# A change to a kernel

A Trainium2 kernel in raw Bass. Each change is traced through the code before it is run; then its result is given, and at the end why.

## The inputs

From the reference program:

~~~python
D_MODEL = 1024
BATCH = 1
SEQ = 1024
DEPTH = 1
CTX_LEN = 256
GRID_W = 64
ROPE_BASE = 10000.0
NORM_EPS = 1e-6
DA_HEADS = 4
DA_QK_DIM = 64
DA_V_DIM = 2 * DA_QK_DIM
DA_WIDTH = DA_HEADS * DA_V_DIM
Q_BLOCK = 128
GLA_HEADS = 4
GLA_K_DIM = 64
GLA_V_DIM = 128
GLA_WIDTH = GLA_HEADS * GLA_V_DIM
GLA_GATE_RANK = 16
GLA_GATE_TAU = 16.0
GLA_CHUNK = 64
MIX_WIDTH = DA_WIDTH + GLA_WIDTH
IN_PROJ_SIZES = (DA_HEADS * 2 * DA_QK_DIM, DA_HEADS * 2 * DA_QK_DIM, DA_WIDTH,
                 GLA_HEADS * GLA_K_DIM, GLA_HEADS * GLA_K_DIM, GLA_WIDTH, GLA_WIDTH,
                 GLA_GATE_RANK, GLA_GATE_RANK)
IN_PROJ_DIM = sum(IN_PROJ_SIZES)
N_GROUPS = 4
EXPERTS_PER_GROUP = 8
N_EXPERTS = N_GROUPS * EXPERTS_PER_GROUP
TOP_K = 2
EXPERT_HIDDEN = 512
DISPATCH_BLOCK = 128
D_RNN = 1024
RNN_BLOCKS = 8
RNN_BLOCK_W = D_RNN // RNN_BLOCKS
CONV_W = 4
LRU_C = 8.0
N_HEADS = 8
QK_NOPE = 128
QK_ROPE = 64
QK_DIM = QK_NOPE + QK_ROPE
V_DIM = 128
Q_LORA = 256
KV_LORA = 256
def setup_inputs(seed=0):
    out = dict(first_inputs(seed))
    for name, value in second_inputs(seed + 1).items():
        if name != "x":
            out[name + "_2"] = value
    return out
def setup_inputs(seed=0):
    import zlib
    import numpy as np
    out = dict(_drawn_inputs(seed))
    spreads = {}
    factors = {'norm_mix_g': 3.309,
     'norm_ffn_g': 3.288,
     'da_lambda': 6.051,
     'da_subln_g': 3.209,
     'gla_gate_b': 2.945,
     'gla_norm_g': 5.729,
     'router_group_b': 8.0,
     'router_expert_b': 4.739,
     'lru_ba_2': 46.541,
     'lru_bx_2': 33.235,
     'q_norm_g_2': 4.217,
     'qk_norm_q_g_2': 3.609,
     'qk_norm_k_g_2': 4.458,
     'router_bg_2': 13.088,
     'router_be_2': 4.722}
    for name, (base, spread) in spreads.items():
        noise = np.random.default_rng([zlib.crc32(name.encode()), seed]).standard_normal(out[name].shape)
        drawn = base * np.exp(spread * noise) if base else spread * noise
        out[name] = jnp.asarray(drawn.astype(out[name].dtype))
    for name, factor in factors.items():
        out[name] = (out[name] * factor).astype(out[name].dtype)
    return out
~~~

## The kernel

This version passes the check below. Parts that the changes do not touch are left out, as marked.

~~~python
from contextlib import ExitStack
import numpy as np
import concourse.bass as bass
from concourse import mybir
P = 128
F32 = mybir.dt.float32
F32R = mybir.dt.float32r
I32 = mybir.dt.int32
U32 = mybir.dt.uint32
ALU = mybir.AluOpType
ACT = mybir.ActivationFunctionType
AX_X = mybir.AxisListType.X
BANK = 512
D = 1024
KD = D // P
T = 1024
TT = T // P
EPS = 1e-6
class Chain:
    def __init__(self, eng, sem):
        self.eng, self.sem, self.n, self.base = eng, sem, 0, 0
    def mark(self, ins):
        ins.then_inc(self.sem, 1)
        self.n += 1
# ... lines 25 to 32 left out
    def __init__(self, nc, ctx):
        self.nc, self.ctx, self.stage_sems = nc, ctx, []
        self.first, self.early = ExitStack(), ExitStack()
    def sem(self, name):
        s = self.nc.alloc_semaphore(name)
        self.stage_sems.append(s)
        return s
# ... lines 40 to 43 left out
    def keep(self, name, shape, dt=F32):
        return self.ctx.enter_context(self.nc.sbuf_tensor(name, shape, dt))
    def keep_early(self, name, shape, dt=F32):
        return self.early.enter_context(self.nc.sbuf_tensor(name, shape, dt))
    def keep_first(self, name, shape, dt=F32):
# ... lines 49 to 51 left out
    core.ident = core.keep("ident", [P, P])
    core.eps = core.keep("eps", [P, 1])
    core.ones = core.keep("ones", [P, P])
    core.chunk_incl = core.keep("chunk_incl", [P, P])
    core.chunk_suffix = core.keep("chunk_suffix", [P, P])
    core.before = core.keep("before", [P, P])
    core.causal = core.keep("causal", [P, P])
# ... lines 59 to 69 left out
    at, n = {}, 0
    for label, r in rows:
        at[label] = slice(n, n + r.shape[0])
# ... lines 73 to 117 left out
        sb = lambda name, shape: ctx.enter_context(nc.sbuf_tensor("open_" + name, shape, F32))
# ... lines 119 to 121 left out
        sums = sb("sums", [P, RUN])
# ... lines 123 to 125 left out
        ps = ctx.enter_context(nc.psum_tensor("open_ps", [P, BANKS, BANK], F32))
# ... lines 127 to 131 left out
        row = lambda c: xt[0:1, c // 2, row_cols(c)]
# ... lines 133 to 346 left out
def pair(core, ctx, name, shape, side="left"):
    return [ctx.enter_context(core.nc.sbuf_tensor(f"{name}_{part}", shape, F32R, side=side)) for part in ("high", "low")]
class Joined:
    def __init__(self, parts, each):
        self.parts, self.each = parts, each
# ... lines 352 to 360 left out
        last = nc.tensor.matmul(dst, a_high, b_high, start=False, stop=(k == len(terms) - 1))
# ... lines 362 to 364 left out
def linear(core, name, h, kc, tokens, w, out, features_first, n_slabs, tail=0, S=512):
    nc = core.nc
    assert n_slabs % 2 == 0
    per = (S // P) * (tokens // BANK) if features_first else tokens // P
    BUF = 4
# ... lines 370 to 381 left out
    copied = [core.sem(f"{name}_copied_act"), core.sem(f"{name}_copied_dve")]
# ... lines 383 to 390 left out
        ps = ctx.enter_context(nc.psum_tensor(f"{name}_ps", [P, BUF, BANK], F32))
# ... lines 392 to 534 left out
def mixer_inputs(core, inp, hT, n_ctx, w, proj, low_rank, qT, kT):
    nc = core.nc
    S, BUF, PARTS = BANK, 4, 4
    CHUNK = KD // PARTS
    KT = n_ctx + TT
# ... lines 540 to 551 left out
    blocks = [slice(t, min(t + BANK, KT * P)) for t in range(0, KT * P, BANK)]
# ... lines 553 to 562 left out
    copied = [core.sem("inproj_copied_act"), core.sem("inproj_copied_dve")]
# ... lines 564 to 567 left out
    with ExitStack() as ctx:
        sb = lambda n, sh: ctx.enter_context(nc.sbuf_tensor(f"inproj_{n}", sh, F32))
# ... lines 570 to 575 left out
        ps = ctx.enter_context(nc.psum_tensor("inproj_ps", [P, BUF, BANK], F32))
        ps_r = ctx.enter_context(nc.psum_tensor("inproj_ps_r", [P, BANK], F32))
        ps_t = ctx.enter_context(nc.psum_tensor("inproj_ps_t", [P, 2, BANK], F32))
# ... lines 579 to 581 left out
        with nc.Block(no_gpsimd_drain=True) as block:
# ... lines 583 to 597 left out
            def _(pe):
# ... lines 599 to 634 left out
                for n in range(BUF, len(items)):
# ... lines 636 to 639 left out
                    before = n - BUF
                    if before < TURNED:
                        pe.wait_ge(taken, before + 1)
                    else:
                        pe.wait_ge(copied[before % 2], copies(before) + 1)
# ... lines 645 to 649 left out
            def copy_item(eng, copy, n):
# ... lines 651 to 656 left out
                copy(stage[:, n % BUF, 0:width], ps[:, n % BUF, 0:width]).then_inc(copied[n % 2], 1)
            @block.scalar
            def _(act):
# ... lines 660 to 665 left out
                def place(n):
# ... lines 667 to 669 left out
                    nc.scalar.copy(dst, ps_t[:, n % 2].rearrange("p (h n) -> p h n", h=DA_H)).then_inc(placed, 1)
                high_slab(0)
                high_slab(1)
                for n, (s, i, cols) in enumerate(items):
                    if n == starts[s] + len(slabs[s]) // 2 and 1 <= s < len(slabs) - 1:
                        high_slab(s + 1)
                    if n == LOW_RANK_AT + 1:
# ... lines 677 to 682 left out
                        act.wait_ge(r_copied, len(blocks))
                        for j, toks in enumerate(blocks):
                            act.dma_start(low_rank[:, toks], cross[j * R:(j + 1) * R, 0:toks.stop - toks.start]).then_inc(r_stored, 16)
# ... lines 686 to 694 left out
                    if n >= TURNED:
                        act.wait_ge(copied[n % 2], copies(n) + 1)
# ... lines 697 to 700 left out
                act.wait_ge(r_stored, 16 * len(blocks))
# ... lines 702 to 746 left out
def in_projection(core, inp, proj, low_rank, mod_rows, heads, of_heads):
# ... lines 748 to 750 left out
    core.v1, core.at1 = place_columns(core, "v1", tables[0])
    core.v2, core.at2 = place_columns(core, "v2", tables[1])
    core.mods = core.keep_early("mods", [P, 2, 2 * KD])
    core.mix_scale = core.keep_early("mix_scale", [P, 2, KD])
    core.cond = core.keep_early("cond", [P, KD, LANE])
    core.pick_wide = core.keep_early("pick_wide", [P, P])
    with ExitStack() as ctx:
# ... lines 758 to 760 left out
        tiles = [(inp["ctx"][0, i * P:(i + 1) * P, :], core.mix_scale[:, 1], shift[1]) for i in range(n_ctx)]
        tiles += [(inp["x"][0, i * P:(i + 1) * P, :], core.mix_scale[:, 0], shift[0]) for i in range(TT)]
        opening(core, inp, tables, tiles, hT, mod_rows)
        qT, kT = [heads.enter_context(nc.sbuf_tensor(n, shape, F32)) for n, shape in of_heads]
        mixer_inputs(core, inp, hT, n_ctx, inp["w_in"][0], proj, low_rank, qT, kT)
# ... lines 766 to 772 stand in the diff
    CT = KT - TT
    SCALE = DA_DIM ** -0.5
    W = DA_H * 2 * DA_DIM
    with ExitStack() as ctx:
        sb = lambda n, s, d=F32: ctx.enter_context(nc.sbuf_tensor("da_" + n, s, d))
        v = sb("v", [P, KT, DA_H * DA_V])
        o = sb("o", [P, TT, DA_H, DA_V])
        lam4 = sb("lam4", [1, 4, DA_DIM])
        lam = sb("lam", [1, 8])
        neglam = sb("neglam", [P, 1])
        g = sb("g", [P, 1])
        ss = sb("head_sums", [P, 3, TT * DA_H])
        small_in = core.sem("da_small_in")
        v_in = core.sem("da_v_in")
        lam_sum, lam_exp = core.sem("da_lam_sum"), core.sem("da_lam_exp")
        lam_ready, lam_wide = core.sem("da_lam_ready"), core.sem("da_lam_wide")
        s_done = core.sem("da_scores_done")
# ... lines 790 to 793 left out
        a_copied = [core.sem("da_a_copied_act"), core.sem("da_a_copied_dve")]
# ... lines 795 to 801 left out
        GROUPS = [range(c, min(c + 4, KT)) for c in range(0, KT, 4)]
        G = len(GROUPS)
        assert G == 3
        TURN_LAG, WEIGH_LAG = 2, 3
        with ExitStack() as c2:
            s2 = lambda n, s, d=F32: c2.enter_context(nc.sbuf_tensor("da_" + n, s, d))
            p = s2("p", [P, TURN_LAG + 1, 2, NK])
            aT = s2("aT", [P, 2, KT, P])
            st = s2("st", [P, 2, 8])
            l0 = s2("l0", [P, 2, DA_H])
# ... lines 812 to 819 stand in the diff
                def _(sp):
                    sp.dma_start(lam4[:], inp["da_lambda"]).then_inc(small_in, 16)
                    sp.dma_start(g[:], inp["da_subln_g"].rearrange("o p -> p o")).then_inc(small_in, 16)
                    sp.dma_start(v[:], proj[:, 2 * W:3 * W].rearrange("(t p) n -> p t n", p=P)).then_inc(v_in, 16)
                    sp.wait_ge(zero_ready, 1)
                    for rows in beyond_rows:
# ... lines 826 to 852 stand in the diff
                            pe.wait_ge(a_copied[1], u + 1)
                        else:
                            pe.wait_ge(a_copied[0], 2 * u + (1 if gi == 0 else 2))
# ... lines 856 to 867 stand in the diff
                        t, h = u // DA_H, u % DA_H
                        if gi == 0 and h == 0 and t >= 1:
                            pe.wait_ge(o_read, t)
                        if u == 0 and gi == 0:
                            pe.wait_ge(v_in, 16)
                        copied(u, gi)
                        for c in GROUPS[gi]:
                            last = nc.tensor.matmul(ps_o[:, h, :], aT[:, u % 2, c, :],
                                                    v[:, c, h * DA_V:(h + 1) * DA_V],
                                                    start=(c == 0), stop=(c == KT - 1))
                        if gi == G - 1:
                            last.then_inc(o_done, 1)
                    for n in range(U + WEIGH_LAG):
                        if n < U:
# ... lines 882 to 888 stand in the diff
                            turn_group(n - TURN_LAG, 0)
                        if weighing:
# ... lines 891 to 898 left out
                def copy_turned(eng, copy, which, u, gi):
                    group = GROUPS[gi]
                    eng.wait_ge(a_turned, u * G + gi + 1)
# ... lines 902 to 908 stand in the diff
                        act.wait_ge(o_read, t + 1)
                        if t >= 1:
# ... lines 911 to 916 left out
                    nc.scalar.activation(lam[:, 2:4], lam[:, 0:2], ACT.Exp).then_inc(lam_exp, 1)
                    for n in range(U + TURN_LAG):
# ... lines 919 to 923 left out
                        if n < U:
                            t, h = n // DA_H, n % DA_H
                            if n >= TURN_LAG + 1:
                                act.wait_ge(a_turned, (n - TURN_LAG) * G)
# ... lines 928 to 938 left out
                def _(dve):
# ... lines 940 to 960 left out
                    dve.wait_ge(small_in, 32)
# ... lines 962 to 965 left out
                    for n in range(U + WEIGH_LAG):
# ... lines 967 to 969 left out
                        if n == 0:
                            dve.wait_ge(lam_exp, 1)
                            ch.link(V.tensor_tensor(lam[:, 4:5], lam[:, 3:4], lam[:, 2:3], ALU.subtract))
# ... lines 973 to 979 stand in the diff
                        if n >= WEIGH_LAG and (n - WEIGH_LAG) % DA_H == DA_H - 1:
                            read_results((n - WEIGH_LAG) // DA_H)
# ... lines 982 to 984 left out
        turn_normed(core, "da_mix", o, ss, g, mix)
# ... lines 986 to 993 left out
        ps = ctx.enter_context(nc.psum_tensor(f"{name}_ps", [P, 3, BANK], F32))
# ... lines 995 to 1031 left out
def rope_tables():
    n_freq, grid = 16, 64
    inv = np.power(np.float32(10000.0), -np.arange(n_freq, dtype=np.float32) / n_freq).astype(np.float32)
    tok = np.arange(T)
    pos = np.stack([tok // grid, tok % grid], -1).astype(np.float32)
    ang = (pos[:, :, None] * inv).astype(np.float32).reshape(T, 2 * n_freq)
# ... lines 1038 to 1044 stand in the diff
    C0 = 3 * 512
    HK = GLA_H * GLA_K
    HV = GLA_H * GLA_V
    with ExitStack() as ctx:
        sb = lambda n, s, d=F32: ctx.enter_context(nc.sbuf_tensor("gla_" + n, s, d))
        qd = sb("q_dec", [P, TT, 2, 2, P])
        ki = sb("k_inv", [P, TT, 2, 2, P])
        state = sb("state", [P, KT, 2, 2, 2, GLA_V])
        decay = sb("decay", [P, KT, 2, 2, 2])
# ... lines 1054 to 1061 stand in the diff
        own = core.sem("gla_dve")
        acts = core.sem("gla_act")
# ... lines 1064 to 1083 left out
        gain_loaded = core.sem("ada_gain_loaded")
        ada_used, sums_copied = core.sem("ada_used"), core.sem("ada_sums_copied")
        row_done, row_scaled, row_taken = core.sem("ada_row_done"), core.sem("ada_row_scaled"), core.sem("ada_row_taken")
        row_stored = core.sem("ada_row_stored")
        with ExitStack() as c2:
# ... lines 1089 to 1097 stand in the diff
            eb = s2("eb", [P, 2, 2, 2, P])
            enb = s2("enb", [P, 2, 2, 2, P])
            ek = s2("ek", [P, 2, 2, HK])
            ke = s2("ke", [P, 2, 2, HK])
            ps_z, ps_b, ps_k, ps_q = pt("ps_z"), pt("ps_b"), pt("ps_k"), pt("ps_q")
            ps_s = c2.enter_context(nc.psum_tensor("gla_ps_s", [P, 2, 2, 2, GLA_V], F32))
            row = s2("ada_row", [1, 2, BANK])
            gain = s2("ada_gain", [1, D])
            sums = s2("ada_sums", [P, BANK])
            ps_x, ps_y = pt("ada_ps"), pt("ada_ps_row")
            STEPS = KT + 2
            loads = lambda i: 16 * (i // RING + 1)
# ... lines 1110 to 1139 stand in the diff
                        if part_at(n - 3) is not None and part_at(n - 3) + 2 < PARTS:
                            load_bias(part_at(n - 3) + 2)
                        if part_at(n - 2) is not None:
                            c = part_at(n - 2)
                            sp.wait_ge(row_taken, c + 1)
                            sp.dma_start(mod_rows[EARLY_ROWS + c // 2:EARLY_ROWS + c // 2 + 1, row_cols(c)], row[:, c % 2]) \
                                .then_inc(row_stored, 16)
                        if part_at(n - 1) == PARTS - 1:
                            sp.wait_ge(ada_used, 2 * PARTS)
# ... lines 1149 to 1160 stand in the diff
                    for c in range(PARTS):
                        for half in range(2):
# ... lines 1163 to 1167 left out
                def _(pe):
# ... lines 1169 to 1187 left out
                    def turn_qk(i):
                        pe.wait_ge(x_in[i % RING], loads(i))
# ... lines 1190 to 1216 left out
                    def sum_row(c):
                        pe.wait_ge(sums_copied, c + 1)
# ... lines 1219 to 1228 stand in the diff
                        if part_at(n - 1) is not None:
                            sum_row(part_at(n - 1))
                        if part_at(n) is not None:
                            conditions(part_at(n), 0)
                        if n >= 2:
                            if n == 2:
                                pe.wait_ge(v_in, 16)
# ... lines 1236 to 1265 left out
                def _(dve):
                    ch = Chain(dve, own)
                    V = nc.vector
                    def gate(i):
# ... lines 1270 to 1272 left out
                        V.scalar_tensor_tensor(gates[:, i % 2], ps_z[:], 0.0, az[:], ALU.min, ALU.subtract).then_inc(g_ready, 1)
                    def decayed(i):
                        b = i % 2
                        dve.wait_ge(exp_done, i + 1)
                        dve.wait_ge(x_in[i % RING], loads(i))
# ... lines 1278 to 1306 left out
                    def take_row(c):
# ... lines 1308 to 1311 left out
                        else:
                            dve.wait_ge(gain_loaded, 16)
# ... lines 1314 to 1316 left out
                            V.tensor_tensor(row[:, c % 2], row[:, c % 2], gain[:, row_cols(c)], ALU.mult).then_inc(row_taken, 1)
# ... lines 1318 to 1344 left out
        scaled, gated = core.sem("gla_scaled"), core.sem("gla_gated")
        turned = core.sem("gla_turned")
# ... lines 1347 to 1352 stand in the diff
        OB = 3
        with ExitStack() as c2:
            s2 = lambda n, s, d=F32: c2.enter_context(nc.sbuf_tensor("gla_" + n, s, d))
            sT = s2("sT", [P, 2, 2, 2, 2, P])
            o = s2("o", [P, OB, GLA_H, GLA_V])
            junk = s2("junk", [P, GLA_H, GLA_V])
# ... lines 1359 to 1361 left out
            ps_t = c2.enter_context(nc.psum_tensor("gla_ps_t", [P, 2, BANK], F32))
# ... lines 1363 to 1365 left out
            with nc.Block(no_gpsimd_drain=True) as block:
# ... lines 1367 to 1461 left out
                def _(act):
                    nc.scalar.activation(gr[:], gr[:], ACT.Silu).then_inc(silu_done, 1)
                    def root(n):
                        act.wait_ge(o_done, n + 1)
                        if n >= 1:
                            act.wait_ge(squared, n * GLA_H)
                        for h in range(GLA_H):
                            nc.scalar.activation(junk[:, h], head(n, h), ACT.Square, accum_out=st[:, n, 0, h:h + 1]).then_inc(squared, 1)
                        act.wait_ge(squared, (n + 1) * GLA_H)
# ... lines 1471 to 1491 left out
class Choice:
    def __init__(self, core, ctx, name, G, rt, side="left"):
        sb = lambda n, s, d=F32: ctx.enter_context(core.nc.sbuf_tensor(f"{name}_{n}", s, d, side=side))
        self.G, self.E = G, rt.E
        self.lg = sb("lg", [P, TT, G + rt.E])
        self.idx = sb("idx", [P, P])
        self.tok, self.own_row = sb("tok", [P, TT]), sb("own_row", [P, rt.NB])
        self.thr = sb("thr", [P, rt.steps])
        self.first, self.beyond = sb("first", [P, rt.E]), sb("beyond", [P, rt.E])
        self.gp = sb("gp", [P, TT, 8])
        self.gm, self.em = sb("gm", [P, TT, 8]), sb("em", [P, TT, 8])
        self.gi, self.ei = sb("gi", [P, TT, 8], U32), sb("ei", [P, TT, 8], U32)
        self.gif, self.eif = sb("gif", [P, TT]), sb("eif", [P, TT, 2])
        self.gsel = sb("gsel", [P, TT, G])
        self.prod = sb("prod", [P, G, EPG])
        self.ein = sb("ein", [P, TT, EPG])
        self.picks = sb("picks", [P, TT, 2, rt.E])
        self.both = sb("both", [P, TT, rt.E])
        self.earlier = sb("earlier", [P, TT + 1, rt.E])
# ... lines 1511 to 1522 left out
def residual_norm(core, name, hT, w, x, gate, out, gain, shift, rows_out, router, choice, rt, w_pair=None, late=()):
    nc = core.nc
    wg, we, bg, be = router
    G, GE = wg.shape[1], wg.shape[1] + we.shape[1]
    wv = w.rearrange("(k p) n -> p k n", p=P)
    RB, XB, HB = 3, 3, 2
    w_in = [core.sem(f"{name}_w_in{b}") for b in range(RB)]
    x_in = [core.sem(f"{name}_x_in{b}") for b in range(XB)]
    small_in = core.sem(f"{name}_small_in")
# ... lines 1532 to 1546 left out
    with ExitStack() as ctx:
        sb = lambda n, s, d=F32: ctx.enter_context(nc.sbuf_tensor(f"{name}_{n}", s, d))
# ... lines 1549 to 1556 left out
        else:
            gain_vector, gain = gain[0], sb("gain", [P, D])[:]
        ps = ctx.enter_context(nc.psum_tensor(f"{name}_ps", [P, 2, 2 * BANK], F32))
        ps_t = ctx.enter_context(nc.psum_tensor(f"{name}_ps_t", [P, 2 * BANK], F32))
# ... lines 1561 to 1777 left out
class Routing:
    def __init__(self, core, name, E, slots):
        self.E, self.slots = E, slots
        self.first_over = E * slots // P
        self.over = beyond_blocks(slots)
        self.steps = -(-(T - slots) // P)
        self.NB = self.first_over + self.over
        self.dest = core.ctx_keep(f"{name}_dest", [P, TT, 2], I32)
        self.weight = core.ctx_keep(f"{name}_weight", [P, TT, 2], F32)
        self.row_tok = core.ctx_keep(f"{name}_row_tok", [P, self.NB], I32)
        self.row_from = core.ctx_keep(f"{name}_row_from", [P, self.NB], I32)
        self.row_to = core.ctx_keep(f"{name}_row_to", [P, self.NB], I32)
        self.block_e = core.ctx_keep(f"{name}_block_e", [1, self.over], I32)
        self.used = core.ctx_keep(f"{name}_used", [1, 1], I32)
def route(core, name, choice, rt, weights):
    nc = core.nc
    E, NB = rt.E, rt.NB
    SLOTS, OVER, STEPS = rt.slots, rt.over, rt.steps
    G, lg = choice.G, choice.lg
# ... lines 1797 to 1802 left out
    with ExitStack() as ctx:
        sb = lambda n, s, d=F32: ctx.enter_context(nc.sbuf_tensor(f"{name}_{n}", s, d))
# ... lines 1805 to 1807 left out
        picks, both, earlier = choice.picks, choice.both, choice.earlier
# ... lines 1809 to 1828 left out
        ps_t = ctx.enter_context(nc.psum_tensor(f"{name}_ps_t", [P, BANK], F32))
# ... lines 1830 to 1920 left out
    def __init__(self, core, ctx, name, blocks, w_gate, w_up, w_down):
        F = w_gate.shape[2]
        self.chunk = KD // 2 * F
        self.loaded = [core.sem(f"{name}_w_loaded{b}") for b in range(self.RAW)]
        self.raw = ctx.enter_context(core.nc.sbuf_tensor(f"{name}_raw", [P, self.RAW, self.chunk], F32))
        self.x = [ctx.enter_context(core.nc.sbuf_tensor(f"{name}_x{b}", [P, D], F32)) for b in range(2)]
        self.x_cleared = core.sem(f"{name}_x_cleared")
        gate_v, up_v, down_v = (w.rearrange("e (p h k) n -> e h p (k n)", p=P, h=2) for w in (w_gate, w_up, w_down))
        self.views = [gate_v[:, 0], up_v[:, 0], gate_v[:, 1], up_v[:, 1], down_v[:, 0], down_v[:, 1]]
        self.GU, self.DN = range(4), range(4, self.PARTS)
        self.order = []
        for n in range(blocks + 1):
            if n < blocks:
                self.order += [(e, c) for c in self.GU for e in self.experts(n) if (e, c) not in self.order]
            if n >= 1:
                self.order += [(e, c) for c in self.DN for e in self.experts(n - 1) if (e, c) not in self.order]
        self.place = {part: i for i, part in enumerate(self.order)}
        self.last_block = {e: n for n in range(blocks) for e in self.experts(n)}
# ... lines 1939 to 1949 left out
    def load_first(self, sp):
        for i in range(self.EARLY):
            self.load(sp, i)
# ... lines 1953 to 1957 left out
    def __init__(self, core, ctx, name, w_gate, w_up, w_down):
        F = w_gate.shape[2]
        self.gu_loaded = [core.sem(f"{name}_gu_loaded{b}") for b in range(self.BUFS)]
        self.d_loaded = [core.sem(f"{name}_d_loaded{b}") for b in range(self.BUFS)]
        self.gu = ctx.enter_context(core.nc.sbuf_tensor(f"{name}_gu", [P, self.BUFS, 2, 2, KD, F], F32))
        self.dn = ctx.enter_context(core.nc.sbuf_tensor(f"{name}_dn", [P, self.BUFS, 2, F // P, D], F32))
        self.x = [ctx.enter_context(core.nc.sbuf_tensor(f"{name}_x{b}", [P, D], F32)) for b in range(2)]
        self.x_cleared = core.sem(f"{name}_x_cleared")
        self.views = [w.rearrange("(m e) (p k) n -> m p e (k n)", p=P, e=2) for w in (w_gate, w_up, w_down)]
# ... lines 1967 to 1973 left out
    def load_first(self, sp):
        for b in range(self.BUFS):
            self.load_gate_up(sp, b, b)
            self.load_down(sp, b, b)
# ... lines 1978 to 1984 left out
    HK = KD // 2
    raw, loaded = weights.raw, weights.loaded
    assert LANE_BLOCKS * P == LANE_EXPERTS * rt.slots and F == BANK and N % LANE_BLOCKS == 0
    sem = lambda n: core.sem(f"{name}_{n}")
# ... lines 1989 to 1999 left out
        sb = lambda n, s, d=F32: ctx.enter_context(nc.sbuf_tensor(f"{name}_{n}", s, d))
# ... lines 2001 to 2175 left out
def expert_pairs(core, name, rt, xn_rows, weights, F, y_rows):
    nc = core.nc
    KF = F // P
    E = rt.first_over
    HALF = rt.slots
    assert E % 2 == 0 and 2 * HALF == P and 2 * F == BANK
    gu, dn, gu_loaded, d_loaded = weights.gu, weights.dn, weights.gu_loaded, weights.d_loaded
    side = lambda e: slice(e * HALF, (e + 1) * HALF)
# ... lines 2184 to 2198 left out
        sb = lambda n, s, d=F32: ctx.enter_context(nc.sbuf_tensor(f"{name}_{n}", s, d))
# ... lines 2200 to 2269 left out
                    def __init__(self, it, j):
                        self.n = it * PERIOD + j
                        self.par, self.buf = j % 2, j % BUFS
                        self.half, self.turn = it * BUFS + j // 2, it * 2 + j // BUFS
# ... lines 2274 to 2411 left out
def experts_beyond(core, name, rt, xn_rows, w_gate, w_up, w_down, y_rows):
# ... lines 2413 to 2415 left out
    E = rt.E
# ... lines 2417 to 2434 left out
        sb = lambda n, s, d=F32: ctx.enter_context(nc.sbuf_tensor(f"{name}_{n}", s, d))
# ... lines 2436 to 2526 left out
    def __init__(self, core, ctx, name, x):
        self.x = x
        self.tiles = ctx.enter_context(core.nc.sbuf_tensor(f"{name}_x", [P, TT, D], F32))
        self.loaded = [core.sem(f"{name}_x_loaded{b}") for b in range(2)]
# ... lines 2531 to 2534 left out
def combine(core, name, rt, y_rows, ahead, out):
    nc = core.nc
    YB, XB = 5, 4
# ... lines 2538 to 2543 left out
        sb = lambda n, s, d=F32: ctx.enter_context(nc.sbuf_tensor(f"{name}_{n}", s, d))
# ... lines 2545 to 2589 left out
        core.ctx_keep = lambda n, s, d: ctx.enter_context(nc.sbuf_tensor(n, s, d))
        rt = Routing(core, "rt1", inp["expert_w_gate"].shape[1], SLOTS1)
        router = [inp[n][0] for n in ("router_group_w", "router_expert_w", "router_group_b", "router_expert_b")]
        G = router[0].shape[1]
# ... lines 2594 to 2621 left out
    def __init__(self, core, ctx, inp, x, w):
        sb = lambda n, s: ctx.enter_context(core.nc.sbuf_tensor(f"cn_{n}", s, F32, side="right"))
        self.gains = inp["final_norm_g"], inp["norm1_g_2"][0]
        self.x, self.w = x, w
        self.raw = sb("w_raw", [P, KD, w.shape[1]])
        self.xt = sb("x", [P, self.FIRST, D])
        self.g_final, self.g_next = sb("g_final", [P, D]), sb("g_next", [P, D])
        self.w_in, self.x_first = core.sem("cn_w_in"), core.sem("cn_x_first")
        self.g_in, self.g_next_in = core.sem("cn_g_in"), core.sem("cn_g_next_in")
# ... lines 2631 to 2635 left out
def combine_norms(core, inp, rt, y_rows, x, gate, out, uT, ahead, c_rows):
    nc = core.nc
    YB, XB, IB = 3, 3, ahead.FIRST
# ... lines 2639 to 2642 left out
    g_final, g_next, g_in, g_next_in = ahead.g_final, ahead.g_next, ahead.g_in, ahead.g_next_in
# ... lines 2644 to 2647 left out
    x_in = [core.sem(f"cn_x_in{b}") for b in range(IB)]
# ... lines 2649 to 2664 left out
        sb = lambda n, s: ctx.enter_context(nc.sbuf_tensor(f"cn_{n}", s, F32))
# ... lines 2666 to 2670 left out
        ps = ctx.enter_context(nc.psum_tensor("cn_ps", [P, 2, 2 * BANK], F32))
# ... lines 2672 to 2864 left out
def recurrent_branch(core, inp, uT, hg, gate_cols, gT):
    nc = core.nc
    v, at = core.v2, core.at2
    RB, HK = 3, KD // 2
# ... lines 2869 to 2872 left out
    g_in = core.sem("rnn_g_in")
# ... lines 2874 to 2893 left out
    with ExitStack() as ctx:
        sb = lambda n, s, d=F32: ctx.enter_context(nc.sbuf_tensor("rnn_" + n, s, d))
# ... lines 2896 to 2902 left out
        lam = sb("lam", [P, 8, KD])
        ps_x = ctx.enter_context(nc.psum_tensor("rnn_ps_x", [P, 2 * BANK], F32))
        ps_y = ctx.enter_context(nc.psum_tensor("rnn_ps_y", [P, 2 * BANK], F32))
        ps = ctx.enter_context(nc.psum_tensor("rnn_ps", [P, 2, 2 * BANK], F32))
# ... lines 2907 to 2910 left out
        with nc.Block(no_gpsimd_drain=True) as block:
# ... lines 2912 to 3027 left out
            def _(dve):
# ... lines 3029 to 3057 left out
                for c in range(ALL):
                    if c + 1 < ALL:
                        split_slab(c + 1)
                    if c < KD:
# ... lines 3062 to 3066 left out
                        for j in range(1, CONV):
                            ins = V.scalar_tensor_tensor(xc[:, b], xp[b][:, j:j + T], tap(j), xc[:, b], ALU.mult, ALU.add)
# ... lines 3069 to 3091 left out
def mla_front(core, inp, c_rows, qnT, knT, qrT, krT, vt, rq):
# ... lines 3093 to 3101 left out
    HALF = ROPE // 2
    v2, at2 = core.v2, core.at2
    sem = lambda n: core.sem(f"mf_{n}")
    small_in, gain_in, wq_in, wkv_in = sem("small_in"), sem("gain_in"), sem("wq_in"), sem("wkv_in")
# ... lines 3106 to 3118 left out
        sb = lambda n, s, d=F32: ctx.enter_context(nc.sbuf_tensor("mf_" + n, s, d))
# ... lines 3120 to 3134 left out
        ps_t = ctx.enter_context(nc.psum_tensor("mf_ps_t", [P, 2, BANK], F32))
# ... lines 3136 to 3401 left out
def mla_attention(core, name, qnT, knT, qrT, krT, v, rq):
# ... lines 3403 to 3409 left out
    sem = lambda n: core.sem(f"{name}_{n}")
# ... lines 3411 to 3413 left out
    copied = [sem("copied_act"), sem("copied_dve")]
# ... lines 3415 to 3417 left out
    with ExitStack() as ctx:
        sb = lambda n, s, d=F32: ctx.enter_context(nc.sbuf_tensor(f"{name}_{n}", s, d))
# ... lines 3420 to 3424 left out
        ps = ctx.enter_context(nc.psum_tensor(f"{name}_ps", [P, 2, 2 * BANK], F32))
        ps_t = ctx.enter_context(nc.psum_tensor(f"{name}_ps_t", [P, 2, BANK], F32))
# ... lines 3427 to 3548 left out
def merged_product(core, name, o, oT, w, aT, gT, mT):
    nc = core.nc
    wv = w.rearrange("(k p) n -> p k n", p=P)
    BUF = 2
# ... lines 3553 to 3564 left out
    with ExitStack() as ctx:
        sb = lambda n, s, d=F32: ctx.enter_context(nc.sbuf_tensor(f"{name}_{n}", s, d))
# ... lines 3567 to 3569 left out
        ps = ctx.enter_context(nc.psum_tensor(f"{name}_ps", [P, 2, 2 * BANK], F32))
        halves = [slice(h * BANK, (h + 1) * BANK) for h in range(2)]
        with nc.Block(no_gpsimd_drain=True) as block:
# ... lines 3573 to 3609 left out
            def _(act):
# ... lines 3611 to 3615 left out
                def gates(c):
# ... lines 3617 to 3665 left out
LATENT = slice(2 * D, 2 * D + 256 + 256 + ROPE)
# ... lines 3667 to 3690 left out
def second_block(core, inp, x3, s, x4, xn, y, out):
    nc = core.nc
    with ExitStack() as ctx:
        core.ctx_keep = lambda n, s, d: ctx.enter_context(nc.sbuf_tensor(n, s, d))
        rt = Routing(core, "rt2", inp["exp_w1_2"].shape[1], P // 2)
        router = [inp[n][0] for n in ("router_wg_2", "router_we_2", "router_bg_2", "router_be_2")]
        G = router[0].shape[1]
# ... lines 3698 to 3704 left out
        with ExitStack() as c2:
            ahead = RowsAhead(core, c2, "comb2", x4)
# ... lines 3707 to 3717 left out
def program(nc, inp, out):
# ... lines 3719 to 3721 left out
    with ExitStack() as ctx:
        core = Core(nc, ctx)
        proj = scratch("proj", (n_ctx + T, 6 * BANK))
        low_rank = scratch("low_rank", (inp["w_in"].shape[2] - 6 * BANK, n_ctx + T))
        mod_rows = scratch("mod_rows", (4, D))
        heads = ExitStack()
        of_heads = [("da_qT", [P, DA_H, T]), ("da_kT", [P, DA_H, n_ctx + T])]
        qT, kT = in_projection(core, inp, proj, low_rank, mod_rows, heads, of_heads)
        y1 = scratch("y1", (y_blocks(N_EXPERTS1, SLOTS1) * P, D))
# ... lines 3731 to 3739 stand in the diff
        core.gate_rows = core.keep_first("gate_rows", [P, 2, D])
        x1, x3, x4 = (scratch(f"x{i}", (T, D)) for i in (1, 3, 4))
        xn1, xn2 = scratch("xn1", (T, D)), scratch("xn2", (T, D))
        s = {name: scratch(name, shape) for name, shape in (
# ... lines 3744 to 3755 left out
    given.update(rope_cos=cos, rope_sin=sin, inv_freq=inv_freq())
# ... lines 3757 to 3764 left out
~~~

## The check

Each version is built for the chip and then run in the instruction-level simulator with its race detector on. The run must end, and the outputs must be finite and agree with the reference within bounds. A version can fail by a data race, a semaphore race, a deadlock, NaN or inf, wrong values, a read of memory that it has not written, or a refusal by the build. The simulator fills memory that was never written with NaN and refuses most reads of bytes that still belong to an earlier tile. The race detector takes semaphore waits and drains, with what follows from them, as order. Queue order serves between TensorE's matmuls and transposes, except in the row-tile case below; on another engine it does not order a compute instruction's write after an earlier compute instruction's read, whatever the distance. It also counts as data races, when nothing orders them, two engines on one PSUM bank and 32-partition quadrant, reads included; two matmuls from different row tiles of one tiling mode into one bank and quadrant; and two Pool instructions in which different Q7 cores both read or both write the same 16 partitions, the cores being counted from each operand's start partition. A wait on an engine's compute instruction covers its earlier compute instructions. Most reads of SBUF or PSUM bytes last written under another tensor's name are refused, padding included.

## Change 1, to the kernel above

~~~diff
--- before.py
+++ after.py
@@ -766,7 +766,7 @@
     return qT, kT
 DA_H, DA_DIM, DA_V = 4, 64, 128
 LAMBDA_INIT = 0.2
-def diff_attention(core, inp, proj, qT, kT, mix, beyond_rows):
+def diff_attention(core, inp, proj, qT, kT, mix, beyond_rows, early):
     nc = core.nc
     NK = proj.shape[0]
     KT = NK // P
@@ -812,8 +812,12 @@
             products = s2("lam_products", [1, 2, DA_DIM])
             junk = s2("junk", [P, DA_H, DA_V])
             zero = s2("zero", [P, D])
-            ps = [c2.enter_context(nc.psum_tensor(f"da_s{m}", [P, 3 * BANK], F32)) for m in range(2)]
-            ps_t = c2.enter_context(nc.psum_tensor("da_t", [P, BANK], F32))
+            ps_s = c2.enter_context(nc.psum_tensor("da_s", [P, 5 * BANK], F32))
+            ps = [ps_s[:, m * NK:(m + 1) * NK] for m in range(2)]
+            ps_t = c2.enter_context(nc.psum_tensor("da_t", [P, 2, BANK], F32))
+            assert 2 * NK == 5 * BANK
+            blocks = [[(max(b, m * NK) - m * NK, min(b + BANK, (m + 1) * NK) - m * NK)
+                       for b in range(0, 5 * BANK, BANK) if b + BANK > m * NK and b < (m + 1) * NK] for m in range(2)]
             ps_o = c2.enter_context(nc.psum_tensor("da_ops", [P, DA_H, DA_V], F32))
             with nc.Block(no_gpsimd_drain=True) as block:
                 @block.sync
@@ -826,27 +830,27 @@
                         n = rows.shape[0] // P
                         sp.dma_start(rows.rearrange("(j p) n -> p j n", p=P),
                                      zero[:].unsqueeze(1).broadcast_to([P, n, D])).then_inc(zeros_stored, 16)
+                    early.load_first(sp)
                     sp.wait_ge(zeros_stored, 16 * len(beyond_rows))
                 @block.gpsimd
                 def _(pool):
+                    early.fill(nc)
                     nc.gpsimd.memset(zero[:], 0.0).then_inc(zero_ready, 1)
                 @block.tensor
                 def _(pe):
                     def scores(u):
                         t, h = u // DA_H, u % DA_H
-                        starts = list(range(0, NK, BANK))
-                        ahead = [(0, n0) for n0 in starts] + [None]
-                        behind = [None] + [(1, n0) for n0 in starts]
+                        ahead = [(0, n0, n1) for n0, n1 in blocks[0]] + [None]
+                        behind = [None] + [(1, n0, n1) for n0, n1 in blocks[1]]
                         if u >= 1:
                             pe.wait_ge(e_done, 2 * u - 1)
                         for step, pair_of in enumerate(zip(ahead, behind)):
                             if u >= 1 and step == 1:
                                 pe.wait_ge(e_done, 2 * u)
-                            for m, n0 in filter(None, pair_of):
-                                w = min(BANK, NK - n0)
-                                last = nc.tensor.matmul(ps[m][:, n0:n0 + w], qT[64 * m:64 * m + 64, h, t * P:(t + 1) * P],
-                                                        kT[64 * m:64 * m + 64, h, n0:n0 + w], start=True, stop=True)
-                                if n0 + w == NK:
+                            for m, n0, n1 in filter(None, pair_of):
+                                last = nc.tensor.matmul(ps[m][:, n0:n1], qT[64 * m:64 * m + 64, h, t * P:(t + 1) * P],
+                                                        kT[64 * m:64 * m + 64, h, n0:n1], start=True, stop=True)
+                                if n1 == NK:
                                     last.then_inc(s_done, 1)
                     def copied(u, gi):
                         if gi == 1:
@@ -856,12 +860,11 @@
                     def turn_group(u, gi):
                         if gi == 0:
                             pe.wait_ge(a_ready, u + 1)
-                        if gi >= 1:
-                            copied(u, gi - 1)
-                        elif u >= 1:
-                            copied(u - 1, G - 1)
+                        before = u * G + gi - 2
+                        if before >= 0:
+                            copied(before // G, before % G)
                         for j, c in enumerate(GROUPS[gi]):
-                            last = nc.tensor.transpose(ps_t[:, j * P:(j + 1) * P],
+                            last = nc.tensor.transpose(ps_t[:, (u * G + gi) % 2, j * P:(j + 1) * P],
                                                        p[:, u % (TURN_LAG + 1), 0, c * P:(c + 1) * P], core.ident[:])
                         last.then_inc(a_turned, 1)
                     def weigh_group(u, gi):
@@ -882,7 +885,7 @@
                             scores(n)
                         if n == 1:
                             pe.wait_ge(lam_ready, 1)
-                            nc.tensor.matmul(ps_t[:, 0:1], core.ones[0:1, :], lam[:, 5:6], start=True, stop=True) \
+                            nc.tensor.matmul(ps_t[:, 1, 0:1], core.ones[0:1, :], lam[:, 5:6], start=True, stop=True) \
                                 .then_inc(lam_wide, 1)
                         turning, weighing = 0 <= n - TURN_LAG < U, 0 <= n - WEIGH_LAG < U
                         if turning:
@@ -902,7 +905,8 @@
                     if u >= 2:
                         eng.wait_ge(o_done, u - 1)
                     copy(aT[:, u % 2, group[0]:group[-1] + 1, :],
-                         ps_t[:, 0:len(group) * P].rearrange("p (c q) -> p c q", q=P)).then_inc(a_copied[which], 1)
+                         ps_t[:, (u * G + gi) % 2, 0:len(group) * P].rearrange("p (c q) -> p c q", q=P)) \
+                        .then_inc(a_copied[which], 1)
                 @block.scalar
                 def _(act):
                     def squares(t):
@@ -973,7 +977,7 @@
                             V.tensor_scalar(lam[:, 5:6], lam[:, 4:5], -LAMBDA_INIT, None, ALU.add).then_inc(lam_ready, 1)
                         if n == 1:
                             dve.wait_ge(lam_wide, 1)
-                            ch.mark(V.tensor_copy(neglam[:], ps_t[:, 0:1]))
+                            ch.mark(V.tensor_copy(neglam[:], ps_t[:, 1, 0:1]))
                             ch.link(V.tensor_scalar(g[:], g[:], 1.0 - LAMBDA_INIT, None, ALU.mult))
                         if 0 <= n - TURN_LAG < U:
                             copy_turned(dve, V.tensor_copy, 1, n - TURN_LAG, 1)
@@ -1038,7 +1042,35 @@
     return np.cos(ang).astype(np.float32), np.sin(ang).astype(np.float32)
 GLA_H, GLA_K, GLA_V, GLA_R, GLA_C = 4, 64, 128, 16, 64
 GLA_TAU = 16.0
-def gated_linear_attention(core, inp, proj, low_rank, mod_rows, right):
+class GatesAhead:
+    RING = 4
+    def __init__(self, core, ctx, inp, proj, low_rank):
+        sb = lambda n, s: ctx.enter_context(core.nc.sbuf_tensor("gla_" + n, s, F32, side="right"))
+        HK = GLA_H * GLA_K
+        self.inp, self.proj, self.low_rank = inp, proj, low_rank
+        self.CT = proj.shape[0] // P - TT
+        self.qk = sb("qk", [P, self.RING, 2 * HK])
+        self.lrT = sb("lrT", [GLA_R + 1, 2, proj.shape[0]])
+        self.w2 = sb("w2", [GLA_R + 1, 2, HK])
+        self.filled = core.sem("gla_filled")
+        self.small_in = core.sem("gla_small_in")
+        self.x_in = [core.sem(f"gla_x_in{b}") for b in range(self.RING)]
+    def fill(self, nc):
+        nc.gpsimd.memset(self.lrT[:], 1.0).then_inc(self.filled, 1)
+        nc.gpsimd.memset(self.w2[:], 0.0).then_inc(self.filled, 1)
+    def load_qk(self, sp, i):
+        C0, HK = 3 * 512, GLA_H * GLA_K
+        lo = HK if i < self.CT else 0
+        sp.dma_start(self.qk[:, i % self.RING, lo:2 * HK], self.proj[i * P:(i + 1) * P, C0 + lo:C0 + 2 * HK]) \
+            .then_inc(self.x_in[i % self.RING], 16)
+    def load_first(self, sp):
+        sp.wait_ge(self.filled, 2)
+        sp.dma_start(self.lrT[0:GLA_R], self.low_rank.rearrange("(d r) t -> r d t", d=2)).then_inc(self.small_in, 16)
+        sp.dma_start(self.w2[0:GLA_R], self.inp["gla_gate_w2"][0].rearrange("d r n -> r d n")).then_inc(self.small_in, 16)
+        sp.dma_start(self.w2[GLA_R:GLA_R + 1], self.inp["gla_gate_b"]).then_inc(self.small_in, 16)
+        for i in range(self.RING):
+            self.load_qk(sp, i)
+def gated_linear_attention(core, inp, proj, low_rank, mod_rows, right, early, close_early):
     nc = core.nc
     KT = proj.shape[0] // P
     CT = KT - TT
@@ -1054,8 +1086,8 @@
         v = sb("v", [P, KT, HV])
         g = sb("gain", [P, 1])
         gr = sb("gr", [P, TT, HV])
-        x_in = [core.sem(f"gla_x_in{b}") for b in range(4)]
-        small_in = core.sem("gla_small_in")
+        x_in, small_in = early.x_in, early.small_in
+        g_in = core.sem("gla_g_in")
         v_in = core.sem("gla_v_in")
         gr_in = core.sem("gla_gr_in")
         prepared = core.sem("gla_prepared")
@@ -1089,9 +1121,8 @@
             s2 = lambda n, s, d=F32: c2.enter_context(nc.sbuf_tensor("gla_" + n, s, d))
             pt = lambda n: c2.enter_context(nc.psum_tensor("gla_" + n, [P, BANK], F32))
             RING = 4
-            qk = s2("qk", [P, RING, 2 * HK])
-            lrT = s2("lrT", [GLA_R + 1, 2, KT * P])
-            w2 = s2("w2", [GLA_R + 1, 2, HK])
+            qk, lrT, w2 = early.qk, early.lrT, early.w2
+            assert RING == early.RING
             after = s2("after", [P, 2, P])
             az = s2("az", [P, 2 * HK])
             gates = s2("gates", [P, 2, 2 * HK])
@@ -1110,30 +1141,20 @@
             with nc.Block(no_gpsimd_drain=True) as block:
                 @block.sync
                 def _(sp):
-                    sp.wait_ge(prepared, 1)
-                    sp.dma_start(lrT[0:GLA_R], low_rank.rearrange("(d r) t -> r d t", d=2)).then_inc(small_in, 16)
-                    sp.dma_start(w2[0:GLA_R], inp["gla_gate_w2"][0].rearrange("d r n -> r d n")).then_inc(small_in, 16)
-                    sp.dma_start(w2[GLA_R:GLA_R + 1], inp["gla_gate_b"]).then_inc(small_in, 16)
-                    sp.dma_start(g[:], inp["gla_norm_g"].rearrange("o p -> p o")).then_inc(small_in, 16)
+                    sp.dma_start(v[:], proj[:, C0 + 2 * HK:C0 + 2 * HK + HV].rearrange("(t p) n -> p t n", p=P)).then_inc(v_in, 16)
+                    sp.dma_start(g[:], inp["gla_norm_g"].rearrange("o p -> p o")).then_inc(g_in, 16)
                     def load_qk(i):
                         if i >= RING:
                             sp.wait_ge(ke_ready, i - RING + 1)
                             sp.wait_ge(qk_turned, i - RING + 1)
-                        lo = HK if i < CT else 0
-                        sp.dma_start(qk[:, i % RING, lo:2 * HK], proj[i * P:(i + 1) * P, C0 + lo:C0 + 2 * HK]) \
-                            .then_inc(x_in[i % RING], 16)
+                        early.load_qk(sp, i)
                     def load_bias(c):
                         if c >= 2:
                             sp.wait_ge(row_stored, 16 * (c - 1))
                         sp.dma_start(row[:, c % 2], inp["b_ada"][:, part_cols(c)]).then_inc(bias_loaded[c % 2], 16)
-                    for i in range(RING):
-                        load_qk(i)
-                        if i == 1:
-                            sp.dma_start(v[:], proj[:, C0 + 2 * HK:C0 + 2 * HK + HV].rearrange("(t p) n -> p t n", p=P)) \
-                                .then_inc(v_in, 16)
-                            load_bias(0)
-                            load_bias(1)
-                            sp.dma_start(gain[:], inp["norm_ffn_g"]).then_inc(gain_loaded, 16)
+                    load_bias(0)
+                    load_bias(1)
+                    sp.dma_start(gain[:], inp["norm_ffn_g"]).then_inc(gain_loaded, 16)
                     for n in range(1, STEP_OF(PARTS - 1) + 3):
                         if n + RING - 1 < KT:
                             load_qk(n + RING - 1)
@@ -1149,12 +1170,10 @@
                             lo = C0 + 2 * HK + HV
                             sp.dma_start(gr[:], proj[CT * P:, lo:lo + HV].rearrange("(t p) n -> p t n", p=P)).then_inc(gr_in, 16)
                     sp.wait_ge(row_stored, 16 * PARTS)
-                    sp.wait_ge(small_in, 64)
+                    sp.wait_ge(g_in, 16)
                     sp.wait_ge(gr_in, 16)
                 @block.gpsimd
                 def _(pool):
-                    nc.gpsimd.memset(lrT[:], 1.0)
-                    nc.gpsimd.memset(w2[:], 0.0)
                     nc.gpsimd.tensor_tensor(after[:, 0], core.chunk_suffix[:], core.ident[:], ALU.subtract)
                     nc.gpsimd.tensor_tensor(after[:, 1], core.chunk_incl[:], core.ident[:], ALU.subtract) \
                         .then_inc(prepared, 1)
@@ -1219,10 +1238,12 @@
                         if c >= 1:
                             pe.wait_ge(row_taken, c)
                         nc.tensor.matmul(ps_y[:], core.pick_wide[:], sums[:], start=True, stop=True).then_inc(row_done, 1)
-                    pe.wait_ge(small_in, 64)
+                    pe.wait_ge(small_in, 48)
                     for n in range(STEPS):
                         if n < KT:
                             gate_logits(n)
+                        if n == 1:
+                            pe.wait_ge(prepared, 1)
                         if 1 <= n < KT + 1:
                             decays(n - 1)
                             turn_qk(n - 1)
@@ -1347,6 +1368,7 @@
         high_done, low_done = core.sem("gla_high_done"), core.sem("gla_low_done")
         order_f = [(t, s) for t in range(KT) for s in range(2)]
         order_b = [(t, s) for t in [*range(CT)][::-1] + [*range(CT, KT)][::-1] for s in (1, 0)]
+        close_early()
         high, low = pair(core, right, "mixT_gla", [P, GLA_H, T], side="right")
         tile_of = lambda n: TT - 1 - n
         advances = lambda n: 2 * CT + 2 * n
@@ -3731,9 +3753,11 @@
         y2 = scratch("y2", (y_blocks(N_EXPERTS2, P // 2) * P, D))
         right = ExitStack()
         mix_da = pair(core, right, "mixT_da", [P, DA_H, T], side="right")
-        diff_attention(core, inp, proj, qT, kT, mix_da, [y1, y2])
+        gates = ExitStack()
+        early = GatesAhead(core, gates, inp, proj, low_rank)
+        diff_attention(core, inp, proj, qT, kT, mix_da, [y1, y2], early)
         heads.close()
-        mix_gla = gated_linear_attention(core, inp, proj, low_rank, mod_rows, right)
+        mix_gla = gated_linear_attention(core, inp, proj, low_rank, mod_rows, right, early, gates.close)
         core.end_stage()
         core.early.close()
         mix = [Joined([a, b], DA_H) for a, b in zip(mix_da, mix_gla)]
~~~

### Trace

1. Hunks in order.
- `diff_attention` gains `early`.
- The two 3-bank score tensors become one `da_s` of 5 banks, `ps[m]` at column `m * NK`. `da_t` grows to 2 banks. `blocks` is new.
- SP calls `early.load_first(sp)`, Pool calls `early.fill(nc)`, and `scores` walks `blocks`; `e_done` and `s_done` counts are unchanged.
- `turn_group` waits for the copy two groups back and alternates `ps_t` banks.
- The `lam` matmul, `copy_turned` and the `neglam` copy take bank indices.
- New `GatesAhead`: `qk`, `lrT`, `w2` on the right side; semaphores `filled`, `small_in`, `x_in`.
- GLA takes these from `early` and adds `g_in`. The SP wait on `prepared`, the first loads and two memsets go.
- PE waits `small_in` 48, and `prepared` at n == 1.
- `close_early()` comes before `mixT_gla`; `program` builds `early`.

2. PSUM space. `NK` = 256 + 1024 = 1280, KT = 10, and 2 × 1280 = 2560 = 5 × 512, so the assert holds. `da_s` 5 banks, `da_t` 2, `da_ops` 4 × 128 fp32 = 1. The total is 8 of 8.

3. `blocks` by hand, b = 0, 512, 1024, 1536, 2048.
- m = 0 keeps b < 1280: (0,512), (512,1024), (1024,1280). Banks 0, 1 and columns 0–255 of bank 2.
- m = 1 keeps b + 512 > 1280: (0,256), (256,768), (768,1280). Absolute columns 1280–1535, 1536–2047, 2048–2559: columns 256–511 of bank 2, then banks 3 and 4.

Every matmul stays inside one bank, and each map ends on `n1 == NK`, so `s_done` still rises twice per unit. Bank 2 now belongs to both maps.

4. PE issue order in `scores(u)`. `zip(ahead, behind)` yields four steps:
- step 0: m0 → bank 0
- step 1: m0 → bank 1, then m1 (0,256) → bank 2
- step 2: m0 (1024,1280) → bank 2, `s_done` +1, then m1 → bank 3
- step 3: m1 → bank 4, `s_done` +1

The last matmul of step 1 and the first of step 2 are neighbours on the queue and both write bank 2.

5. Are these two from different row tiles? The operands are `qT[64 * m:64 * m + 64, h, t * P:(t + 1) * P]` and `kT[64 * m:64 * m + 64, h, n0:n1]`. For m = 0 they start at partition 0, for m = 1 at partition 64, each with 64 contraction rows. The Trainium skill, "TensorE: Matmul & The Clock Gate", states that the row position of a tile follows the start partition of its operands and that matmuls in distinct row groups run at the same time. So these are two row tiles of one tiling mode. The stationary operand has 128 columns, so both outputs cover partitions 0–127, all four quadrants of bank 2.

6. Does a wait stand between them? The waits in `scores` are `pe.wait_ge(e_done, 2 * u - 1)` before step 0 and `pe.wait_ge(e_done, 2 * u)` under `step == 1`, issued before that step's matmuls. Both precede the m1 write to bank 2. At u = 0 both sit behind `u >= 1` and are skipped. At u = 5 the values are 9 and 10, again ahead of the pair; the last unit has the same shape. The m1 (0,256) matmul carries no `then_inc`, since 256 ≠ 1280, so nothing can wait on its completion before step 2. The Trainium skill, "PSUM — Partial Sum Buffer", states that different row tiles may not use one bank together and that the guard is by bank and quadrant, not by address; disjoint columns do not separate them. The check's rule gives queue order no force across row tiles of one tiling mode in one bank and quadrant. The pair is an unordered bank conflict, present from `scores(0)`. In the old layout each map had its own 3-bank tensor, so the interleave never met in a bank.

7. The written-bits in bank 2. Both writes use `start=True, stop=True`. The second clears the bank's bits but leaves the data of columns 256–511, and nothing accumulates there. Values are not disturbed by that.

8. Readers of bank 2 across units. Step 0 of unit u writes bank 0 after `e_done` ≥ 2u − 1; both bank 2 writes come after `e_done` ≥ 2u, which by the count is both maps of unit u − 1 consumed. Within a unit, the first `s_done` follows the last PE write to bank 2 in issue order. Whether a ScalarE read of map 0 can meet a VectorE read of map 1 in bank 2 rests on lines 928–938 and 940–969, which are left out.

9. `ps_t` alternation. Group q = u × 3 + gi writes bank q % 2 and waits on group q − 2, the previous user of that bank. q = 2: `copied(0, 0)`, `a_copied[0]` ≥ 1. q = 3: `copied(0, 1)`, `a_copied[1]` ≥ 1. q = 4: `copied(0, 2)`, `a_copied[0]` ≥ 2. q = 95 (u = 31, gi = 2): before = 93, `copied(31, 0)`, ≥ 63. `copy_turned` reads the same index after `a_turned` ≥ q + 1. Copies q and q + 1 run on different banks.

10. `neglam` against q = 1, which writes bank 1 with no `copied` wait (before = −1). PE has passed `pe.wait_ge(a_ready, 1)` at gi = 0. Whether `a_ready` follows the `neglam` copy is decided in lines left out. The old q = 0 transpose overwrote the same read column behind that same wait, but the printed lines do not close this; it stays open.

11. `early.fill` and `load_first`. Each memset increments `filled`, and `sp.wait_ge(self.filled, 2)` orders the three DMAs after both. Pool precedes it with no wait, so no cycle forms with `zero_ready`. The memsets write different tensors from partition 0, 17 partitions each, core for core alike. Row 16 of `lrT` keeps 1.0; `w2` row 16 is loaded. `small_in` receives 3 × 16 = 48, matching `pe.wait_ge(small_in, 48)`. `x_in[i]` reaches 16 = `loads(i)` for i = 0..3, and i = 4 waits on `ke_ready` and `qk_turned` ≥ 1 before reaching 32.

12. Removed waits. `sp.wait_ge(prepared, 1)` used to order `after` before PE through `small_in`; `pe.wait_ge(prepared, 1)` at n == 1 stands before `decays(0)`. `g` is covered by `sp.wait_ge(g_in, 16)` at the block's end, as `small_in` 64 did. Any read of `w2`, `lrT` or `after` inside `gate_logits` lies in omitted lines. `close_early()` frees the right-side buffers before `mixT_gla` takes them, in stack order; SBUF totals cannot be formed.

13. Weighing. The bank 2 pair of steps 4 to 6 is certain on every schedule and arises at the first `scores` call, ahead of the open questions in steps 8 and 10, which are only possible and later. PSUM fits, so a build refusal is less likely, and the semaphore counts agree. The forecast is a data race, reported as two row tiles writing bank 2 of `da_s`.

Verdict before the run: it fails with a data race (chance of passing: 5 in 100).

### Result

The version failed with a data race.

~~~text
PsumBankConflict: PSUM bank conflict (core 0): PE WRITE(da_s) and the earlier PE WRITE(da_s) both use PSUM bank 2, partitions 0-31, and nothing orders them: the earlier instruction is PE instruction #1633 and engine PE is only synchronized with PE instructions through #1630. PSUM collision: two Tensor Engine matmuls from different row tiles (stationary operands at SBUF partitions 64 and 0, tiling mode 64x128) write the same PSUM bank quadrant (partitions 0-127 and 0-127) without ordering. The PE array runs different row tiles of one tiling mode concurrently; on trn2 this is NRT error 1004 (PSUM_COLLISION) at 4 or more fp32 columns per matmul and silently wrong sums at 1-2 columns.
Prior Instruction I-2976 :  PE Matmult out=[dt.float32@da_s_set+1280:[[2560, 128], [1, 256]]] in=[dt.float32@da_kT_set+327680:[[5120, 64], [1, 256]], dt.float32@da_qT_set+262144:[[4096, 64], [1, 128]]] start_tensor_calc=True stop_tensor_calc=True tile_size=(64, 128) tile_position=(64, 0) 
Current Instruction I-2977 :  PE Matmult out=[dt.float32@da_s_set+1024:[[2560, 128], [1, 256]]] in=[dt.float32@da_kT_set+1024:[[5120, 64], [1, 256]], dt.float32@da_qT_set:[[4096, 64], [1, 128]]] start_tensor_calc=True stop_tensor_calc=True tile_size=(64, 128) tile_position=(0, 0)  update:S[da_scores_done]++1
~~~

## Trying a fix

Step 6 found this fault. I-2976 is map 1's block (0,256), `da_s` column 1280, row tile 64; I-2977 is map 0's block (1024,1280), column 1024, row tile 0. Both write bank 2. A completion count between them orders them while keeping the 5-bank layout.

~~~diff
--- before.py
+++ after.py
@@ -788,4 +788,5 @@
         lam_ready, lam_wide = core.sem("da_lam_ready"), core.sem("da_lam_wide")
         s_done = core.sem("da_scores_done")
+        bank_shared = core.sem("da_bank_shared")
         e_done = core.sem("da_exp_done")
         nb_ready = core.sem("da_bias_ready")
@@ -849,6 +850,10 @@
                                 pe.wait_ge(e_done, 2 * u)
                             for m, n0, n1 in filter(None, pair_of):
+                                if m == 0 and n1 == NK:
+                                    pe.wait_ge(bank_shared, u + 1)
                                 last = nc.tensor.matmul(ps[m][:, n0:n1], qT[64 * m:64 * m + 64, h, t * P:(t + 1) * P],
                                                         kT[64 * m:64 * m + 64, h, n0:n1], start=True, stop=True)
+                                if m == 1 and n0 == 0:
+                                    last.then_inc(bank_shared, 1)
                                 if n1 == NK:
                                     last.then_inc(s_done, 1)
~~~

Each unit adds one to `bank_shared` in step 1 and waits for `u + 1` in step 2, so the wait can be met and separates the two row tiles. Both bank 2 writes still precede map 0's `s_done`. One more semaphore is needed. The main risk is a left-out VectorE read of one map's scores meeting a ScalarE read of the other in bank 2, or a stage end that resets the early semaphores. A pass is likely. Chance of passing: 77 in 100.

The patched version failed with a data race.

~~~text
PsumBankConflict: PSUM bank conflict (core 0): DVE READ(da_s) and the earlier Activation READ(da_s) both use PSUM bank 2, partitions 0-31, and nothing orders them: the earlier instruction is Activation instruction #199 and engine DVE is only synchronized with Activation instructions through #197. Two engines may not access one 2048-byte PSUM bank within the same 32-partition quadrant at the same time, reads included and whether or not their bytes overlap (here partitions 0-127 on Activation and 0-127 on DVE): the bank is one single-ported RAM per partition and the hardware does not arbitrate. On trn2 the NEFF runs to completion and NRT reports TRAINIUM_NC_ERROR_TYPE_PSUM_COLLISION (NRT_EXEC_COMPLETED_WITH_ERR, code 1004), a colliding read can return corrupted data and a colliding Activation or DVE write is mostly dropped; measured for every pairing of a PE write, an Activation read or write and a DVE read or write in one block, clean across quadrants and across banks. Order the two with a semaphore wait, or put them on different banks. (neuron-cc's scheduler fences such pairs, in a p
~~~

### A second try, on top of the first

The first fault is gone and the one it hid shows, the question step 8 left open. The message, cut at its end, has VectorE reading `da_s` in bank 2 while VectorE is synchronized with Activation only through #197, not the read #199. Likely these are VectorE's read of map 1 and ScalarE's read of map 0 in one unit, since both maps now own columns of bank 2; `ps_s` set it off. `s_done` announces map 1 without regard to map 0's reader. A repair can hold map 1's announcement until `e_done` reaches `2 * u + 1`. A wait in `scores` could deadlock if ScalarE copies turned groups first, so Pool relays the announcement: it waits for both counts, writes a private cell and increments `s_done`.

~~~diff
--- before.py
+++ after.py
@@ -814,4 +814,5 @@
             junk = s2("junk", [P, DA_H, DA_V])
             zero = s2("zero", [P, D])
+            relay = s2("relay", [1, 1])
             ps_s = c2.enter_context(nc.psum_tensor("da_s", [P, 5 * BANK], F32))
             ps = [ps_s[:, m * NK:(m + 1) * NK] for m in range(2)]
@@ -838,4 +839,8 @@
                     early.fill(nc)
                     nc.gpsimd.memset(zero[:], 0.0).then_inc(zero_ready, 1)
+                    for u in range(TT * DA_H):
+                        pool.wait_ge(bank_shared, 2 * u + 2)
+                        pool.wait_ge(e_done, 2 * u + 1)
+                        nc.gpsimd.memset(relay[:], 0.0).then_inc(s_done, 1)
                 @block.tensor
                 def _(pe):
@@ -851,10 +856,10 @@
                             for m, n0, n1 in filter(None, pair_of):
                                 if m == 0 and n1 == NK:
-                                    pe.wait_ge(bank_shared, u + 1)
+                                    pe.wait_ge(bank_shared, 2 * u + 1)
                                 last = nc.tensor.matmul(ps[m][:, n0:n1], qT[64 * m:64 * m + 64, h, t * P:(t + 1) * P],
                                                         kT[64 * m:64 * m + 64, h, n0:n1], start=True, stop=True)
-                                if m == 1 and n0 == 0:
+                                if m == 1 and (n0 == 0 or n1 == NK):
                                     last.then_inc(bank_shared, 1)
-                                if n1 == NK:
+                                if m == 0 and n1 == NK:
                                     last.then_inc(s_done, 1)
                     def copied(u, gi):
~~~

Map 1's reader then follows map 0's `e_done`, and the PE writes reach it through Pool's wait. `s_done` keeps two increments per unit; the next unit's first stands behind `e_done` at `2 * u + 2`. PE gains no new stall. The risks sit in left-out lines: VectorE may read both maps before ScalarE's first read, which would deadlock, ScalarE may wait for later VectorE work, or SBUF may lack room for `relay`. A pass is somewhat more likely than not. Chance of passing: 66 in 100.

The patched version passed the check.

The pass bears out the reading of the second message, which rested on left-out lines, as did the deadlock fear. Both faults are cured, though not run on a chip. VectorE's read of map 1 no longer overlaps ScalarE's of map 0. "PE gains no new stall" is too strong: `pe.wait_ge(e_done, 2 * u)` now also waits behind Pool's relay. A wait before map 1's last matmul is another place, untested and open to the same feared deadlock.

## Why change 1 failed

The Trainium skill, "PSUM — Partial Sum Buffer", gives both rules. Different row tiles of one tiling mode must not write one bank and quadrant without ordering. Nor may two engines use one bank and quadrant at the same time, reads included. Disjoint columns help in neither case. Each matmul of the first pair writes 256 fp32 columns, so a trn2 chip would raise error 1004 too; two overlapping reads raise it as well.

Before the change, `nc.psum_tensor(f"da_s{m}", [P, 3 * BANK], F32)` kept the two maps in separate banks, for PE's writes and for the readers alike. Once they share a bank, an order among the writes does not order the readers.

The trace in hindsight. Steps 4 to 6 decided it. Step 8 named the second fault as an open question, and the run of the first try showed it. The patched version keeps the shared bank, the alternating `ps_t` and `GatesAhead`. Its pass therefore settles step 10 in the simulator, where `neglam` is ordered before the transposes of q = 1. It also bears out the counts of steps 9, 11 and 12, and the SBUF space left unsummed suffices, with `relay` added.

To carry over. When a change packs PSUM outputs tighter, map each matmul's columns to banks and check whether matmuls whose operands start at different partitions (different row tiles), in one tiling mode, now write one bank and quadrant with only queue order between them. Then check the same bank and quadrant for accesses by two engines, reads included, with no wait between them.
